# A change to a kernel

A Trainium2 kernel in Tile for eight cores. Each change is traced through the code before it is run; then its result is given, and at the end why.

## The inputs

From the reference program:

~~~python
D_MODEL = 2048
BATCH = 1
SEQ = 256
DEPTH = 2
N_MIXERS = 2
EPS = 1e-6
CONV_WIDTH = 4
SSD_EXPAND = 2
SSD_D_INNER = SSD_EXPAND * D_MODEL
SSD_HEAD_DIM = 64
SSD_HEADS = SSD_D_INNER // SSD_HEAD_DIM
SSD_GROUPS = 8
SSD_HEADS_PER_GROUP = SSD_HEADS // SSD_GROUPS
SSD_D_STATE = 128
SSD_CHUNK = 128
SSD_BC_WIDTH = SSD_GROUPS * SSD_D_STATE
SSD_CONV_DIM = SSD_D_INNER + 2 * SSD_BC_WIDTH
SSD_PROJ = SSD_D_INNER + SSD_CONV_DIM + SSD_HEADS
ML_D_INNER = 2 * D_MODEL
ML_HEADS = 8
ML_V_DIM = ML_D_INNER // ML_HEADS
ML_QK_DIM = ML_V_DIM // 2
ML_QK_WIDTH = 2 * ML_HEADS * ML_QK_DIM
ML_CHUNK = 64
ML_PROJ = ML_QK_WIDTH + 3 * ML_D_INNER + 2 * ML_HEADS
N_SSD = (DEPTH + 1) // 2
N_ML = DEPTH // 2
kernel_name = "hybrid_ssd_mlstm_adaln_trunk"
F32 = jnp.float32
~~~

The reference program's inputs, by name, type and shape, before any split over the cores:

~~~text
x: bfloat16 [1, 256, 2048]
c: bfloat16 [1, 2048]
norm_w: bfloat16 [2, 2048]
ada_w: bfloat16 [2, 2048, 6144]
ada_b: bfloat16 [2, 6144]
ssd_w_in: bfloat16 [1, 2048, 10304]
ssd_conv_w: bfloat16 [1, 4, 6144]
ssd_conv_b: bfloat16 [1, 6144]
ssd_dt_bias: bfloat16 [1, 64]
ssd_a_log: bfloat16 [1, 64]
ssd_d: bfloat16 [1, 64]
ssd_norm_w: bfloat16 [1, 4096]
ssd_w_out: bfloat16 [1, 4096, 2048]
ml_w_in: bfloat16 [1, 2048, 16400]
ml_conv_w: bfloat16 [1, 4, 4096]
ml_conv_b: bfloat16 [1, 4096]
ml_igate_b: bfloat16 [1, 8]
ml_fgate_b: bfloat16 [1, 8]
ml_norm_w: bfloat16 [1, 4096]
ml_w_out: bfloat16 [1, 4096, 2048]
final_norm_w: bfloat16 [2048]
~~~

## The kernel

This version passes the check below. Parts that the changes do not touch are left out, as marked.

~~~python
from concourse import mybir
import concourse.bass as bass
BF = mybir.dt.bfloat16
F32 = mybir.dt.float32
AF = mybir.ActivationFunctionType
ALU = mybir.AluOpType
AX = mybir.AxisListType
ALL = ("core_a", "core_b", "hbm")
GROUPS = [list(range(8))]
EPS = 1e-6
def input_shard_spec():
    return {
        "ssd_w_out": (None, ALL, None),
        "ml_w_out": (None, ALL, None),
        "ssd_norm_w": (None, ALL),
        "ml_norm_w": (None, ALL),
        "ssd_dt_bias": (None, ALL),
        "ssd_a_log": (None, ALL),
        "ssd_d": (None, ALL),
        "ml_igate_b": (None, ALL),
        "ml_fgate_b": (None, ALL),
    }
def kernel(tc, ins, outs):
# ... lines 24 to 32 left out
    with stack:
        cst = stack.enter_context(tc.sbuf_pool(name="cst", bufs=1))
# ... lines 35 to 39 left out
        def acc_t():
            return psA.tile([128, 4, 128], F32, name="acc")
        def mm_t():
            return psM.tile([128, 512], F32, name="mm")
        def sm_t():
            return psS.tile([128, 512], F32, name="sm")
        def wchunk():
            return wp.tile([128, 16, 256], BF, name="wch")
        def t_(shape, dt, name, tag=None):
            return cst.tile(shape, dt, name=name, tag=tag or name)
        def tt(out, a, b, op):
            return dve.tensor_tensor(out=out, in0=a, in1=b, op=op)
        def sts(out, a, s, op0, b, op1):
            return dve.scalar_tensor_tensor(out=out, in0=a, scalar=s, in1=b, op0=op0, op1=op1)
        ET = mybir.EngineType
# ... lines 55 to 94 left out
        def ada_bias(l):
            act.dma_start(out=rowsE[0:6, :],
                          in_=ab[l, :, ds(apid * 256, 256)].rearrange("s (j f) -> s j f", f=128))
        tiny = t_([1, 2], F32, "tiny")
        def preload(f):
            act.activation(tiny[0:1, 0:1], nhalf[0:1, 0:1], f)
        preload(AF.Silu)
        ada_bias(0)
        act.dma_start(out=rowsE[6:10, :], in_=ins["norm_w"][:, ds(apid * 256, 256)].rearrange("l (j f) -> l j f", f=128))
# ... lines 104 to 109 left out
        def load_ada(l, s, parts=4):
            w = wchunk()
            n = 16 // parts
            for h in range(parts):
                lds.append(sp.dma_start(out=w[:, n * h:n * h + n, :],
                                        in_=ada[l][:, n * h:n * h + n, ds(pid * 256 + s * 2048, 256)]))
            return w
# ... lines 117 to 121 left out
        pool.dma_start(out=rows[32:40, :], in_=cwb[:, :, ds(gpid * 128, 128)])
        pool.dma_start(out=rows[40:42, :], in_=ins["ssd_conv_b"][0, 4096:6144].rearrange("(b c) -> b c", b=2)[:, ds(gpid * 128, 128)])
        pool.dma_start(out=rows[42:46, :], in_=ins["ssd_norm_w"].rearrange("l (j f) -> (l j) f", f=128))
        xo = t_([32, 2048], BF, "xo", "eBB")
        def dep(inst, on, sync, reason):
            nm = lambda x: getattr(x, "ins", x)
            tc.add_manual_dep(nm(inst), nm(on).name, mybir.DependencyInfo(
                mybir.DependencyClass.Sync if sync else mybir.DependencyClass.NoSync, mybir.DependencyReason.DATA), reason=reason)
        Wi = ins["ssd_w_in"][0].rearrange("(k p) c -> p k c", p=128)
        Wm = ins["ml_w_in"][0].rearrange("(k p) c -> p k c", p=128)
        def load_cols(W, off, stride):
            w = wchunk()
            for h in range(4):
                lds.append(sp.dma_start(out=w[:, 4 * h:4 * h + 4, :], in_=W[:, 4 * h:4 * h + 4, ds(pid * stride + off, 256)]))
            return w
        i0 = len(lds)
        w_x = [load_cols(Wi, 4096, 512)]
        w_dt = t_([128, 16, 8], BF, "w_dt")
        sp.dma_start(out=w_dt[:], in_=Wi[:, :, ds(pid * 8 + 10240, 8)])
        w_x.append(load_cols(Wi, 4096 + 256, 512))
        ident = t_([128, 128], BF, "ident")
        dve.tensor_copy(ident[:], identf[:])
        def gemv(ps, off, w):
            for j in range(2):
                for k in range(16):
                    o = 2 * (off + j)
                    pe.matmul(ps[:, o:o + 2], w[:, k, j * 128:(j + 1) * 128], c2[:, k, :], start=(k == 0), stop=(k == 15))
        def exchange(dst, src, stream, **kw):
            with tc.collective(replica_groups=GROUPS, shared_outs=[dst], sems=1, stream=stream) as cc:
                inc = cc.remote_dma_broadcast_einops(dst, src, remote_sem=cc.sems[0], **kw)
                cc.wait_inc(cc.sems[0], inc, acquire=[dst])
                return cc.last_trigger
        def fold2(out, ps, n, bias):
            v = ps[:, 0:2 * n].rearrange("p (c two) -> p c two", two=2)
            tt(out, v[:, :, 0], bias, ALU.add)
            tt(out, out, v[:, :, 1], ALU.add)
        powx = []
        ssx = t_([128, 2], F32, "ssx")
        rx = t_([128, 2], F32, "rx")
        xTr = t_([128, 16, 256], BF, "xTr", "s2")
        xnT = [[t_([128, 8, 128], F32, "xnT%d%d" % (h, i), "n%d%d" % (h, i)) for i in range(2)] for h in range(2)]
        rbs = [t_([128, 128], F32, "rb%d" % h) for h in range(2)]
        def colscale(out, col, n=128):
            dg = t_([128, 128], F32, "dg")
            dve.tensor_scalar(out=dg[0:n, 0:n], in0=identf[0:n, 0:n], scalar1=col, scalar2=None, op0=ALU.mult)
            pe.matmul(out, onesf[0:n, :], dg[0:n, 0:n], start=True, stop=True)
        def x_square(h):
            junk = t_([128, 2048], BF, "junk", ("eAA", "eAB")[h])
            act.activation(junk[:], xt[h][:], AF.Square, accum_out=ssx[:, h:h + 1])
        def x_rstd(h):
            dve.tensor_scalar(out=ssx[:, h:h + 1], in0=ssx[:, h:h + 1], scalar1=1.0 / 2048, scalar2=EPS, op0=ALU.mult, op1=ALU.add)
            powx.append(pool.tensor_tensor(out=rx[:, h:h + 1], in0=ssx[:, h:h + 1], in1=nhalf[:], op=ALU.pow))
        def x_bc_mm(h):
            ps = sm_t()
            colscale(ps[:, 0:128], rx[:, h:h + 1])
            return ps
        def x_bcast(h):
            ps = x_bc_mm(h)
            dve.tensor_copy(rbs[h][:], ps[:, 0:128])
        def x_tr(h, kk, eng=None):
            ev = x_tr_mm(h, kk)
            ev(eng)
        def x_tr_mm(h, kk):
            ps = mm_t() if kk < 2 else acc_t()[:].rearrange("p a b -> p (a b)")
            for k2 in range(4):
                k = 4 * kk + k2
                pe.matmul(ps[:, 128 * k2:128 * k2 + 128], xt[h][:, k * 128:k * 128 + 128], ident[:], start=True, stop=True)
            v = ps[:, 0:512].rearrange("p (a b) -> p a b", a=4)
            o = xTr[:, 4 * kk:4 * kk + 4, 128 * h:128 * h + 128]
            def ev(eng):
                if eng is act:
                    act.copy(o, v)
                else:
                    dve.tensor_copy(o, v)
            return ev
        def x_norm(h, kks=range(4)):
            for kk in kks:
                tt(xnT[h][kk // 2][:, 4 * (kk % 2):4 * (kk % 2) + 4, :], xTr[:, 4 * kk:4 * kk + 4, 128 * h:128 * h + 128],
                   rbs[h][:].unsqueeze(1).to_broadcast([128, 4, 128]), ALU.mult)
        def warm_up(n):
            warm = psY.tile([128, 4, 128], F32, name="yps")
            for _ in range(n):
                pe.matmul(warm[:], ident[:], negm[:].unsqueeze(1).to_broadcast([128, 4, 128]), start=True, stop=True)
        x_tr(0, 0, dve)
        x_tr(0, 1, dve)
        cs = t_([16, 128], F32, "cs")
        act.activation(cs[:], crow[:], AF.Silu)
        x_square(0)
        xev = [x_tr_mm(0, kk) for kk in range(2, 4)]
        ps = sm_t()
        pe.matmul(ps[:, 0:16], cs[:], identf[0:16, 0:16], start=True, stop=True)
        c2 = t_([128, 16, 2], BF, "c2")
        dve.tensor_copy(c2[:, :, 0], ps[:, 0:16])
        tt(c2[:, :, 1], ps[:, 0:16], c2[:, :, 0], ALU.subtract)
        x_rstd(0)
        for ev in xev:
# ... lines 218 to 224 left out
        ps = sm_t()
# ... lines 226 to 233 left out
        fold2(m0[:], psm, 4, prm[:, 0:4])
        sts(m0[:, 2:4], m0[:, 2:4], 1.0, ALU.add, prm[:, 6:8], ALU.mult)
        trig0 = exchange(M0[:], m0[:], "m0", repeat="R p f -> S p R f")
        for p_ in powx:
            dep(trig0, p_, False, "token norms before the exchange")
        dep(lds[i0 + 3], trig0, True, "loads behind the modulation exchange")
        x_square(1)
        warm_up(2)
        xev = [x_tr_mm(1, kk) for kk in range(4)]
        warm_up(1)
        prsT = t_([128, 32], F32, "prs")
        prs = prsT[:]
# ... lines 246 to 248 left out
        def prs_make():
            ps = sm_t()
            pe.matmul(ps[:, 0:32], rows[0:64, :], ident[0:64, 16:48], start=True, stop=True)
            pe.matmul(ps[:, 32:40], onesb[0:1, :], brow[0:1, 16:24], start=True, stop=True)
            for i in range(2):
                pe.matmul(ps[0:8, 40 + i:41 + i], brow[0:1, 8 * i:8 * i + 8], onesb[0:1, 0:1], start=True, stop=True)
            dve.tensor_copy(prsT[:], ps[:, 0:32])
            dve.tensor_copy(hb[:], ps[:, 32:40])
            dve.tensor_copy(hcol[:], ps[0:8, 40:42])
        def dg_build(js, eng):
            return [eng.tensor_scalar(out=dgx[:, j, k, :], in0=ident[:], scalar1=prs[:, 4 * k + j:4 * k + j + 1], scalar2=None, op0=ALU.mult)
                    for j in js for k in range(4)]
# ... lines 261 to 266 left out
        def load_wout(name):
            Wo = ins[name][0].rearrange("(k p) d -> p k d", p=128)
            res = []
            for i in range(2):
                w = wp.tile([128, 4, 1024], BF, name="wch")
                for h in range(4):
                    lds.append(sp.dma_start(out=w[:, h, :], in_=Wo[:, h, 1024 * i:1024 * i + 1024]))
                res.append(w)
            return res
        w_o1 = load_wout("ssd_w_out")
        w_a1 = [load_ada(0, 2)] + [load_ada(1, s) for s in range(2)]
        iq = len(lds)
# ... lines 279 to 294 left out
        DI = t_([128, 8, 128], BF, "DI")
        def di_make():
            for h in range(8):
                dve.tensor_scalar(out=DI[:, h, :], in0=ident[:], scalar1=hb[:, h:h + 1], scalar2=None, op0=ALU.mult)
        xres = t_([128, 16, 32], BF, "xres")
        hT = [t_([128, 16, 128], BF, "hT_%d" % h, "hT%d" % h) for h in range(2)]
        def make_h(h, engs, ks=range(16)):
            last = None
            for k in ks:
# ... lines 304 to 306 left out
                if eng is act:
                    act.activation(o, xnT[h][k // 8][:, k % 8, :], AF.Identity, scale=M0[:, r, 2 + j:3 + j], bias=M0[:, r, j:j + 1])
                else:
                    x_ = eng.tensor_scalar(out=o, in0=xnT[h][k // 8][:, k % 8, :], scalar1=M0[:, r, 2 + j:3 + j],
                                           scalar2=M0[:, r, j:j + 1], op0=ALU.mult, op1=ALU.add)
# ... lines 312 to 316 left out
        HE = [dve, dve, pool, dve, dve, dve, pool, dve, act, dve, dve, pool, dve, act, dve, act]
# ... lines 318 to 322 left out
        def dt_mm():
            psd = sm_t()
            psc = psd[:, 256:258]
            for k in range(16):
                pe.matmul(psd[0:40, 0:256], aWb[:, k, :], xTr[:, k, :], start=(k == 0), stop=(k == 15))
            for k in range(16):
                pe.matmul(psc[0:8, 0:2], w_dt[:, k, :], sh2[:, k, :], start=(k == 0), stop=(k == 15))
            return psd, psc
# ... lines 331 to 337 left out
        ares = t_([8, 2, 256], F32, "ares", "cvq")
        na3 = t_([72, 256], BF, "na3", "xb")
        def proj(w, h_of, mid=None):
            ps = acc_t()
            for j in range(2):
                for k in range(16):
                    pe.matmul(ps[:, j, :], w[:, k, 128 * j:128 * j + 128], h_of(k), start=(k == 0), stop=(k == 15))
                if mid is not None and j == 0:
                    mid()
            return ps[:, 0:2, :]
        def h1(h):
            return lambda k: hT[h][:, k, :]
        bc = t_([128, 2, 256], BF, "bc")
        xs = t_([128, 2, 512], BF, "xs")
        xdt = t_([128, 2, 512], BF, "xdt")
        gTs = [t_([128, 4, 128], BF, "gT%d" % h) for h in range(2)]
        fbs = [t_([128, 128], F32, "fb%d" % h) for h in range(2)]
        Md = {}
        Ed = {}
        BLK = {"AA": (0, 0), "AB": (0, 1), "BB": (1, 1)}
        def dt_rest(psd, psc):
            act.copy(dlo[:], psd[32:40, 0:256])
            tt(dtc[:], psc[0:8, 0:1], hcol[:, 0:1], ALU.add)
            tt(dtc[:], psc[0:8, 1:2], dtc[:], ALU.add)
            tt(dlo[:], psd[0:8, 0:256], dlo[:], ALU.add)
            for t in range(2):
                tt(dlo[:, 128 * t:128 * t + 128], dlo[:, 128 * t:128 * t + 128], rbs[t][0:8, :], ALU.mult)
            act.activation(dtr[:], dlo[:], AF.Softplus, bias=dtc[:])
            preload(AF.Exp)
        def av_make():
            dve.tensor_scalar(out=avr[:], in0=dtr[:], scalar1=Acol[:], scalar2=-1.0, op0=ALU.mult, op1=ALU.mult)
            dve.tensor_tensor_scan(out=acs[:], data0=ones8[:], data1=avr[:], initial=0.0, op0=ALU.mult, op1=ALU.add)
            dve.tensor_copy(a3[0:8, :], acs[:])
            tt(ares[:, 0, :], acs[:], a3[0:8, :], ALU.subtract)
            dve.tensor_copy(amid[:], ares[:, 0, :])
            dve.tensor_copy(a3[32:40, :], ares[:, 0, :])
            tt(ares[:, 1, :], ares[:, 0, :], amid[:], ALU.subtract)
            dve.tensor_copy(a3[64:72, :], ares[:, 1, :])
            dve.tensor_scalar(out=na3[:], in0=a3[:], scalar1=-1.0, scalar2=None, op0=ALU.mult)
        def dts_make():
            ps = sm_t()
            for t in range(2):
                pe.matmul(ps[:, 8 * t:8 * t + 8], dtr[:, 128 * t:128 * t + 128], identf[0:8, 0:8], start=True, stop=True)
            dve.tensor_copy(dts[:], ps[:, 0:16].rearrange("p (t h) -> p t h", t=2))
        def e_blk(nm):
            sb, tb = BLK[nm]
            E_ = t_([128, 8, 128], F32, "E" + nm, "e" + nm)
            for q in range(2):
                ps = mm_t()
                v = ps[:].rearrange("p (a b) -> p a b", a=4)
                pe.matmul(v, na3[:, 128 * sb:128 * sb + 128], i3[:, 4 * q:4 * q + 4].unsqueeze(2).to_broadcast([72, 4, 128]),
                          start=True, stop=False, skip_group_check=True)
                for i in range(4):
                    h = 4 * q + i
                    pe.matmul(v[:, i, :], i3[:, h:h + 1].to_broadcast([72, 128]), a3[:, 128 * tb:128 * tb + 128],
                              start=False, stop=(i == 3 and sb != tb), skip_group_check=True)
                if sb == tb:
                    pe.matmul(v, ident[:], negm[:].unsqueeze(1).to_broadcast([128, 4, 128]),
                              start=False, stop=True, skip_group_check=True)
                act.activation(E_[:, 4 * q:4 * q + 4, :], v, AF.Exp)
            Ed[nm] = E_
        def xres_make():
            ps = mm_t()
            for k in range(16):
                pe.matmul(ps[:, 32 * k:32 * k + 32], xo[:, 128 * k:128 * k + 128], ident[0:32, 0:32], start=True, stop=True)
            act.copy(xres[:].rearrange("p a b -> p (a b)"), ps[:])
        def rms_col(pcol, extra=None):
            col = t_([128, 1], F32, "rcol")
            if extra is None:
                dve.tensor_scalar(out=col[:], in0=pcol, scalar1=1.0 / 512, scalar2=EPS, op0=ALU.mult, op1=ALU.add)
            else:
                sts(col[:], pcol, 1.0 / 512, ALU.mult, extra, ALU.add)
            pool.tensor_tensor(out=col[:], in0=col[:], in1=nhalf[:], op=ALU.pow)
            return col
        def conv(out, src, t0, w, b, n=128):
            dve.tensor_scalar(out=out[0], in0=src[0][:, t0:t0 + n], scalar1=w[0][0], scalar2=b[0], op0=ALU.mult, op1=ALU.add)
            dve.tensor_scalar(out=out[1], in0=src[1][:, t0:t0 + n], scalar1=w[1][0], scalar2=b[1], op0=ALU.mult, op1=ALU.add)
            for k in range(1, 4):
                for i in range(2):
                    sts(out[i], src[i][:, t0 + k:t0 + k + n], w[i][k], ALU.mult, out[i], ALU.add)
        def s_x(i, h, mid=None):
            ps = proj(w_x[i], h1(h), mid)
            act.copy(xpre[:, 2 * i:2 * i + 2, 3 + 128 * h:131 + 128 * h], ps)
        def s_xconv(h):
            t0 = 128 * h
            pc = mm_t()
            pe.matmul(pc[:], onesb[0:1, :], brow[0:1, 24:536], start=True, stop=False, skip_group_check=True)
            for j in range(4):
                for k in range(4):
                    pe.matmul(pc[:, 128 * j:128 * j + 128], xpre[:, j, t0 + k:t0 + k + 128], dgx[:, j, k, :],
                              start=False, stop=(j == 3 and k == 3), skip_group_check=True)
            act.activation(xs[:, h, :], pc[:], AF.Silu)
        def s_xdt(h):
            tt(xdt[:, h, :].rearrange("p (h c) -> p h c", h=8), xs[:, h, :].rearrange("p (h c) -> p h c", h=8),
               dts[:, h, :].unsqueeze(2).to_broadcast([128, 8, 64]), ALU.mult)
        def s_bc(h):
            t0 = 128 * h
            ps = proj(w_bc, h1(h))
            act.copy(xpre[:, 4:6, 3 + t0:131 + t0], ps)
        def s_bcconv():
            cv = t_([128, 2, 256], F32, "cvbc", "cvq")
            conv([cv[:, b, :] for b in range(2)], [xpre[:, 4 + b] for b in range(2)], 0,
                 [[prs[:, 16 + 4 * b + k:17 + 4 * b + k] for k in range(4)] for b in range(2)], [prs[:, 24 + b:25 + b] for b in range(2)], 256)
            act.activation(bc[:], cv[:], AF.Silu)
        def s_cb(h, only=None):
            t0 = 128 * h
            for nm in ([only] if only else ["AA"] if h == 0 else ["AB", "BB"]):
                sb = BLK[nm][0]
                pc = mm_t()
                pe.matmul(pc[:, 0:128], bc[:, 0, 128 * sb:128 * sb + 128], bc[:, 1, t0:t0 + 128], start=True, stop=True)
                cb = t_([128, 128], F32, "cb" + nm)
                dve.tensor_copy(cb[:], pc[:, 0:128])
                M = t_([128, 8, 128], BF, "M" + nm)
                for q in range(2):
                    tt(M[:, 4 * q:4 * q + 4, :], Ed[nm][:, 4 * q:4 * q + 4, :], cb[:].unsqueeze(1).to_broadcast([128, 4, 128]), ALU.mult)
                Md[nm] = M
        st = {}
        def s_y(h):
            yps = psY.tile([128, 4, 128], F32, name="yps")
            st["y"] = yps
            for j in range(4):
                for hh in range(2):
                    hd = 2 * j + hh
                    o = yps[64 * hh:64 * hh + 64, j, :]
                    c = slice(64 * hd, 64 * hd + 64)
                    pe.matmul(o, xs[:, h, c], DI[:, hd, :], start=True, stop=False, skip_group_check=True)
                    if h == 0:
                        pe.matmul(o, xdt[:, 0, c], Md["AA"][:, hd, :], start=False, stop=True, skip_group_check=True)
                    else:
                        pe.matmul(o, xdt[:, 0, c], Md["AB"][:, hd, :], start=False, stop=False, skip_group_check=True)
                        pe.matmul(o, xdt[:, 1, c], Md["BB"][:, hd, :], start=False, stop=True, skip_group_check=True)
        def s_z(i, h):
            if i == 0:
                st["sz%d" % h] = t_([128, 4, 128], F32, "sz%d" % h, ("sz", "n10")[h])
            act.activation(st["sz%d" % h][:, 2 * i:2 * i + 2, :], proj(w_z[i], h1(h)), AF.Silu)
        def s_gate(i, h):
            if i == 0:
                st["sq"] = t_([128, 4, 128], BF, "sq")
                st["pss"] = sm_t()
            sz, sq, pss, yps = st["sz%d" % h], st["sq"], st["pss"], st["y"]
            s = slice(2 * i, 2 * i + 2)
            tt(sz[:, s, :], yps[:, s, :], sz[:, s, :], ALU.mult)
            act.activation(sq[:, s, :], sz[:, s, :], AF.Square)
            tt(gTs[h][:, s, :], sz[:, s, :], prs[:, 26 + 2 * i:28 + 2 * i].unsqueeze(2).to_broadcast([128, 2, 128]), ALU.mult)
        def s_ss(i):
            for j in range(2 * i, 2 * i + 2):
                pe.matmul(st["pss"][:, 0:1], st["sq"][:, j, :], onesb[:, 0:1], start=(j == 0), stop=(j == 3))
        def fscale(extra=None):
            return fscale2(rms_col(st["pss"][:, 0:1], extra))
        def fscale2(col):
            dg = t_([128, 128], F32, "dg")
            dve.tensor_scalar(out=dg[:], in0=identf[:], scalar1=col[:], scalar2=None, op0=ALU.mult)
            return dg
        def fbcast(fb, dg):
            pb = sm_t()
            pe.matmul(pb[:, 0:128], onesf[:], dg[:], start=True, stop=True)
            dve.tensor_copy(fb[:], pb[:, 0:128])
        obfs = {}
        def o_mm(w_o, y, kk):
            ps = acc_t()
            for k2 in range(4):
                k = 4 * kk + k2
                w = w_o[k // 8]
                c = (k % 8) * 128
                for j in range(4):
                    pe.matmul(ps[:, k2, :], w[:, j, c:c + 128], y[:, j, :], start=(j == 0), stop=(j == 3))
            return ps
        def o_ev(ps, fb, kk):
            if kk == 0:
                st["obf"] = t_([128, 8, 16, 16], BF, "obf", "n00")
            tt(st["obf"][:, :, 4 * kk:4 * kk + 4, :].rearrange("p s k t -> p k s t"),
               ps[:].rearrange("p k (s t) -> p k s t", s=8),
               fb[:].rearrange("p (s t) -> p s t", s=8).unsqueeze(1).to_broadcast([128, 4, 8, 16]), ALU.mult)
        def o_send(tag):
            rcv = t_([128, 8, 256], BF, "rcv", "n01")
            st["trig"] = exchange(rcv[:], st["obf"][:].rearrange("p s k t -> p s (k t)"), tag, rearrange="R p S f -> S p R f")
            return rcv
        def g_ev(ps, fb, kk):
            if kk == 0:
                st["obf"] = t_([128, 2, 8, 8, 16], BF, "obf", "n00")
                st["rcv"] = t_([128, 2, 8, 128], BF, "rcv", "n01")
            for k2 in range(4):
                k = 4 * kk + k2
                sts(st["obf"][:, k // 8, :, k % 8, :], ps[:, k2, :].rearrange("p (s t) -> p s t", s=8), M2[:, k // 2, k % 2:k % 2 + 1],
                    ALU.mult, fb[:].rearrange("p (s t) -> p s t", s=8), ALU.mult)
        def g_send(tag, i):
            exchange(st["rcv"][:, i], st["obf"][:, i].rearrange("p s k t -> p s (k t)"), tag + str(i), rearrange="R p S f -> S p R f")
        def g_sum0(h):
            ps = mm_t()
            for i in range(2):
                pe.matmul(ps[:, 0:256], ident[:], x1s[h][:, i].rearrange("p k t -> p (k t)"), start=(i == 0), stop=False, skip_group_check=True)
            return ps
        def g_sum(ps, rcv, i):
            for r in range(8):
                pe.matmul(ps[:, 128 * i:128 * i + 128], ident[:], rcv[:, i, r, :], start=False, stop=(r == 7), skip_group_check=True)
        def o_sum(rcv, tag, on_pe):
            if not on_pe:
                sm = t_([128, 256], F32, "psum_" + tag, "rsum")
                dve.tensor_reduce(out=sm[:], in_=rcv[:].rearrange("p r f -> p f r"), axis=AX.X, op=ALU.add)
                return sm[:]
            ps = mm_t()
            for r in range(8):
                pe.matmul(ps[:, 0:256], ident[:], rcv[:, r, :], start=(r == 0), stop=(r == 7))
            return ps[:, 0:256]
        mg = t_([128, 2], F32, "mg")
        MG = t_([128, 8, 2], F32, "MG")
        m1 = t_([128, 4], F32, "m1")
        M1 = t_([128, 8, 4], F32, "M1")
        m2 = t_([128, 2], F32, "m2")
        M2 = t_([128, 8, 2], F32, "M2")
        x1 = [t_([128, 16, 16], F32, "x1_%d" % h) for h in range(2)]
        hT2 = t_([128, 2, 8, 256], BF, "hT2", "s1")
        hT2n = t_([128, 16, 256], BF, "hT2n", "s2")
        def v4(ap):
            return ap.rearrange("p (r j) t -> p r j t", r=8)
        def v3(ap):
            return ap.rearrange("p a b -> p (a b)")
        def mf(M):
            return M.unsqueeze(3).to_broadcast([128, 8, 2, 16])
        def prm2_make():
            ps = sm_t()
            pe.matmul(ps[:, 0:32], rows2[:], ident[0:64, 0:32], start=True, stop=True)
            p2 = t_([128, 32], F32, "prm2")
            dve.tensor_copy(p2[:], ps[:, 0:32])
            return p2
        def mod_gate0():
            ps = sm_t()
            gemv(ps, 0, w_a1[0])
            fold2(mg[:], ps, 2, prm[:, 4:6])
            exchange(MG[:], mg[:], "mg", repeat="R p f -> S p R f")
        def mod_1(i):
            if i == 0:
                st["pm"] = sm_t()
            gemv(st["pm"], 2 * i, w_a1[1 + i])
            if i == 1:
                fold2(m1[:], st["pm"], 4, prm2[:, 0:4])
                sts(m1[:, 2:4], m1[:, 2:4], 1.0, ALU.add, prm[:, 8:10], ALU.mult)
                exchange(M1[:], m1[:], "m1", repeat="R p f -> S p R f")
        def b_x1(h, P1):
            X = x1[h]
            tt(v4(X[:]), P1.rearrange("p (r j t) -> p r j t", r=8, j=2), mf(MG[:]), ALU.mult)
            tt(X[:], X[:], xres[:, :, 16 * h:16 * h + 16], ALU.add)
            sqo = t_([128, 16, 16], BF, "sqo")
            act.activation(sqo[:], X[:], AF.Square)
            st["sqo"] = sqo
        def b_ss():
            pss = sm_t()
            for k in range(16):
                pe.matmul(pss[0:16, 0:1], st["sqo"][:, k, :], onesb[:, 0:1], start=(k == 0), stop=(k == 15))
            col = t_([16, 1], F32, "col16")
            dve.tensor_scalar(out=col[:], in0=pss[0:16, 0:1], scalar1=1.0 / 2048, scalar2=EPS, op0=ALU.mult, op1=ALU.add)
            pool.tensor_tensor(out=col[:], in0=col[:], in1=nhalf[0:16, :], op=ALU.pow)
            st["col"] = col
        def b_h2(h):
            xa = t_([128, 16, 16], F32, "xa")
            pb = sm_t()
            colscale(pb[:, 0:16], st["col"][:], 16)
            tt(xa[:], x1[h][:], pb[:, 0:16].unsqueeze(1).to_broadcast([128, 16, 16]), ALU.mult)
            hown = t_([128, 16, 16], BF, "hown")
            tt(v4(xa[:]), v4(xa[:]), mf(M1[:, :, 2:4]), ALU.mult)
            tt(v4(hown[:]), v4(xa[:]), mf(M1[:, :, 0:2]), ALU.add)
            return exchange(hT2[:, h], v3(hown[:]), "h2%d" % h, repeat="R p f -> S p R f")
        def b_nat(h, engs):
            for k in range(0, 16, 2):
                eng = engs[k // 2 % len(engs)]
                (eng.copy if eng is act else eng.tensor_copy)(
                    hT2n[:, k:k + 2, 128 * h:128 * h + 128].rearrange("p k (r t) -> p k r t", r=8),
                    hT2[:, h, :, 16 * k:16 * k + 32].rearrange("p r (k t) -> p k r t", k=2))
        dg = t_([128, 128], F32, "dg")
        dve.tensor_scalar(out=dg[:], in0=identf[:], scalar1=rx[:, 1:2], scalar2=None, op0=ALU.mult)
        xev[0](dve)
        xev[1](dve)
        def ptt(out, a, b, op):
            return pool.tensor_tensor(out=out, in0=a, in1=b, op=op)
        ptt(aW[:].rearrange("p (r j) c -> p r j c", j=2), w_dt[:].rearrange("p (r j) c -> p r j c", j=2),
            M0[:, :, 2:4].unsqueeze(3).to_broadcast([128, 8, 2, 8]), ALU.mult)
        pool.tensor_copy(aWb[:, :, 0:8], aW[:])
        ptt(aWb[:, :, 32:40], aW[:], aWb[:, :, 0:8], ALU.subtract)
        pool.tensor_copy(sh2[:, :, 0].rearrange("p (r j) -> p r j", j=2), M0[:, :, 0:2])
        ptt(sh2[:, :, 1].rearrange("p (r j) -> p r j", j=2), M0[:, :, 0:2], sh2[:, :, 0].rearrange("p (r j) -> p r j", j=2), ALU.subtract)
        rb_ps = sm_t()
        s_x(0, 0, lambda: pe.matmul(rb_ps[:, 0:128], onesf[:], dg[:], start=True, stop=True))
        dve.tensor_copy(rbs[1][:], rb_ps[:, 0:128])
        x_norm(1)
        psd, psc = dt_mm()
        ph = make_h(1, [act, pool, act, pool, act, pool, act, dve, dve, act, dve, pool, dve, dve, dve, dve])
        prs_make()
        preload(AF.Exp)
        act.activation(Acol[:], hcol[:, 1:2], AF.Exp)
        preload(AF.Softplus)
        for i_ in dg_build([0, 1], pool):
            dep(i_, ph, False, "h first")
        def late(**kw):
            dep(pool.dma_start(**kw), ph, False, "h first")
# ... lines 632 to 649 left out
        sel8 = t_([8, 16, 8], BF, "sel8")
        dve.tensor_copy(sel8[:], ident[0:8, 0:8].unsqueeze(1).to_broadcast([8, 16, 8]))
        s_x(1, 1)
        dts_make()
        dg_build([2, 3], dve)
        s_bc(0)
        e_blk("AA")
        xres_make()
        s_bc(1)
        di_make()
        e_blk("AB")
        e_blk("BB")
        preload(AF.Silu)
        s_bcconv()
        s_xconv(0)
        s_z(0, 0)
        s_cb(0)
        s_xdt(0)
        s_xconv(1)
        s_cb(1, "AB")
        s_z(1, 0)
        s_y(0)
        s_gate(0, 0)
        s_gate(1, 0)
        s_z(0, 1)
        s_ss(0)
        s_ss(1)
        dg = fscale()
        p0 = o_mm(w_o1, gTs[0], 0)
        fbcast(fbs[0], dg)
        o_ev(p0, fbs[0], 0)
        for kk in range(1, 4):
            p0 = o_mm(w_o1, gTs[0], kk)
            o_ev(p0, fbs[0], kk)
        rcvA = o_send("x1a")
        dep(lds[iv - 4], st["trig"], True, "loads behind the exchange")
        prm2 = prm2_make()
        mod_gate0()
        s_xdt(1)
        s_cb(1, "BB")
        mod_1(0)
        mod_1(1)
        s_y(1)
        s_gate(0, 1)
        P1A = o_sum(rcvA, "x1a", True)
        b_x1(0, P1A)
        s_z(1, 1)
        b_ss()
        s_gate(1, 1)
        s_ss(0)
        s_ss(1)
        col = rms_col(st["pss"][:, 0:1])
        tg = b_h2(0)
        dep(lds[iz - 6], tg, True, "loads behind the exchange")
        p0 = o_mm(w_o1, gTs[1], 0)
        dg = fscale2(col)
        p1 = o_mm(w_o1, gTs[1], 1)
        fbcast(fbs[1], dg)
        o_ev(p0, fbs[1], 0)
        p0 = p1
        o_ev(p0, fbs[1], 1)
        for kk in range(2, 4):
            p0 = o_mm(w_o1, gTs[1], kk)
            o_ev(p0, fbs[1], kk)
        rcvB = o_send("x1b")
        wg = t_([128, 16, 2], BF, "wg")
        for i in range(2):
            dve.tensor_copy(wg[:, :, i:i + 1], wgr[:, :, ds(vpid + 8 * i, 1)])
        gb = t_([128, 2], F32, "gb")
        ps = sm_t()
        pe.matmul(ps[:, 0:2], onesb[0:1, :], gbr[0:1, :], start=True, stop=True)
        dve.tensor_copy(gb[:], ps[:, 0:2])
        dve.tensor_scalar(out=gb[:, 1:2], in0=gb[:, 1:2], scalar1=-1.0, scalar2=None, op0=ALU.mult)
        gcol = t_([128, 2, 2], F32, "gcol")
        uc = t_([128, 2], F32, "uc")
        MtA = t_([1, 2, 128], F32, "MtA")
        nMt = t_([1, 2, 128], F32, "nMt")
        nFM = t_([1, 2, 128], F32, "nFM")
        EE = {nm: t_([128, 128], F32, "EE" + nm) for nm in BLK}
        PP = {nm: t_([128, 128], BF, "PP" + nm) for nm in BLK}
        em = t_([128, 2], F32, "em")
        mx = t_([128, 2, 2], F32, "mx")
        qpre = t_([128, 4, 259], BF, "qpre", "xpre")
        dve.memset(qpre[:, :, 0:3], 0.0)
        qkT = t_([128, 4, 256], BF, "qkT", "MAA")
        vb = t_([128, 2, 512], BF, "vb", "MAB")
        yTs = [t_([128, 4, 128], BF, "yT%d" % h, "gT%d" % h) for h in range(2)]
        fb2 = [t_([128, 128], F32, "fbm%d" % h, "fb%d" % h) for h in range(2)]
        def h2(h):
            return lambda k: hT2[:, h, :, 16 * k:16 * k + 16]
        def nms(h):
            return ["AA"] if h == 0 else ["AB", "BB"]
        def m_qk(i, h):
            t0 = 128 * h
            ps = proj((w_q, w_k)[i], h2(h))
            act.copy(qpre[:, 2 * i:2 * i + 2, 3 + t0:131 + t0], ps)
        def m_gates(h):
            t0 = 128 * h
            pg = sm_t()
            for k in range(16):
                pe.matmul(pg[:, 0:2], hT2n[:, k, t0:t0 + 128], wg[:, k, :], start=(k == 0), stop=(k == 15))
            dve.tensor_scalar(out=gcol[:, h, 0:1], in0=pg[:, 0:1], scalar1=gb[:, 0:1], scalar2=None, op0=ALU.add)
            act.activation(gcol[:, h, 1:2], pg[:, 1:2], AF.Softplus, scale=-1.0, bias=gb[:, 1:2])
        def m_scan(h):
            pr = sm_t()
            pe.matmul(pr[0:1, 0:128], gcol[:, h, 1:2], tri[:, 0:128], start=True, stop=False)
            if h:
                pe.matmul(pr[0:1, 0:128], gcol[:, 0, 1:2], onesf[:], start=False, stop=False)
            pe.matmul(pr[0:1, 0:128], gcol[:, h, 0:1], identf[:], start=False, stop=True)
            pe.matmul(pr[0:1, 128:256], gcol[:, h, 1:2], tri[:, 0:128], start=True, stop=(h == 0))
            if h:
                pe.matmul(pr[0:1, 128:256], gcol[:, 0, 1:2], onesf[:], start=False, stop=True)
            pe.matmul(pr[:, 256:257], tri[:, 0:128], gcol[:, h, 1:2], start=True, stop=False)
            if h:
                pe.matmul(pr[:, 256:257], onesf[:], gcol[:, 0, 1:2], start=False, stop=False)
            pe.matmul(pr[:, 256:257], identf[:], gcol[:, h, 0:1], start=False, stop=True)
            dve.tensor_tensor_scan(out=MtA[:, h, :], data0=zeror[:], data1=pr[0:1, 0:128],
                                   initial=(0.0 if h == 0 else MtA[:, 0, 127:128]), op0=ALU.max, op1=ALU.max)
            dve.tensor_copy(uc[:, h:h + 1], pr[:, 256:257])
            dve.tensor_scalar(out=nMt[:, h, :], in0=MtA[:, h, :], scalar1=-1.0, scalar2=None, op0=ALU.mult)
            tt(nFM[:, h, :], pr[0:1, 128:256], MtA[:, h, :], ALU.subtract)
        def m_E(h):
            pE = sm_t()
            for i, nm in enumerate(nms(h)):
                diag = BLK[nm][0] == BLK[nm][1]
                o = pE[:, 128 * i:128 * i + 128]
                pe.matmul(o, onesf[0:1, :], nMt[:, h, :], start=True, stop=not diag, skip_group_check=True)
                if diag:
                    pe.matmul(o, ident[:], negm[:], start=False, stop=True, skip_group_check=True)
            pe.matmul(pE[:, 256:257], nFM[:, h, :], onesf[0:1, 0:1], start=True, stop=True)
            for i, nm in enumerate(nms(h)):
                act.activation(EE[nm][:], pE[:, 128 * i:128 * i + 128], AF.Exp, bias=uc[:, BLK[nm][0]:BLK[nm][0] + 1])
            act.activation(em[:, h:h + 1], pE[:, 256:257], AF.Exp)
        def m_conv(h, ii):
            t0 = 128 * h
            if ii[0] == 0:
                st["cv"] = t_([128, 4, 128], F32, "cvq")
            col = lambda i, k: prm2[:, 6 + 8 * (i // 2) + 2 * k + i % 2:7 + 8 * (i // 2) + 2 * k + i % 2]
            conv([st["cv"][:, i, :] for i in ii], [qpre[:, i] for i in ii], t0,
                 [[col(i, k) for k in range(4)] for i in ii], [prm2[:, 22 + i:23 + i] for i in ii])
        def m_silu(h):
            t0 = 128 * h
            act.activation(qkT[:, :, t0:t0 + 128], st["cv"][:], AF.Silu)
        def m_S(h):
            t0 = 128 * h
            pS = mm_t()
            for i, nm in enumerate(nms(h)):
                sb = BLK[nm][0]
                for j in range(2):
                    pe.matmul(pS[:, 128 * i:128 * i + 128], qkT[:, 2 + j, 128 * sb:128 * sb + 128], qkT[:, j, t0:t0 + 128],
                              start=(j == 0), stop=(j == 1))
            for i, nm in enumerate(nms(h)):
                sts(PP[nm][:], pS[:, 128 * i:128 * i + 128], 1.0 / 16, ALU.mult, EE[nm][:], ALU.mult)
        def m_v(i, h):
            t0 = 128 * h
            ps = acc_t()
            for k in range(16):
                pe.matmul(ps[:, 0:2, :].rearrange("p a b -> p (a b)"), hT2n[:, k, t0:t0 + 128], w_v[i][:, k, :], start=(k == 0), stop=(k == 15))
            act.mul(vb[:, h, 256 * i:256 * i + 256], ps[:, 0:2, :].rearrange("p a b -> p (a b)"), 0.5)
        def m_num(h):
            nm_ = nms(h)
            pd = sm_t()
            for i, nm in enumerate(nm_):
                pe.matmul(pd[:, 0:1], PP[nm][:], onesb[:, 0:1], start=(i == 0), stop=(i == len(nm_) - 1))
            nps = psY.tile([128, 4, 128], F32, name="yps")
            st["n"] = nps
            for j in range(4):
                c = slice(128 * j, 128 * j + 128)
                for i, nm in enumerate(nm_):
                    pe.matmul(nps[:, j, :], vb[:, BLK[nm][0], c], PP[nm][:], start=(i == 0), stop=(i == len(nm_) - 1))
            m = mx[:, h, :]
            dve.tensor_copy(m[:, 0:1], pd[:, 0:1])
            sts(m[:, 0:1], m[:, 0:1], -1.0, ALU.mult, m[:, 0:1], ALU.max)
            tt(m[:, 0:1], m[:, 0:1], em[:, h:h + 1], ALU.max)
            sts(m[:, 1:2], m[:, 0:1], EPS, ALU.mult, m[:, 0:1], ALU.mult)
        def m_om(i, h):
            if i == 0:
                st["og"] = t_([128, 4, 128], F32, "og", "sz")
            act.activation(st["og"][:, 2 * i:2 * i + 2, :], proj(w_og[i], h2(h)), AF.Tanh, scale=0.5)
        def m_o(i, h):
            if i == 0:
                st["gn%d" % h] = t_([128, 4, 128], F32, "gn%d" % h, ("MBB", "eAB")[h])
                st["sq"] = t_([128, 4, 128], BF, "sq")
                st["pss"] = sm_t()
            og, gn, sq = st["og"], st["gn%d" % h], st["sq"]
            s = slice(2 * i, 2 * i + 2)
            sts(v3(og[:, s, :]), v3(og[:, s, :]), 1.0, ALU.add, v3(st["n"][:, s, :]), ALU.mult)
            act.activation(sq[:, s, :], og[:, s, :], AF.Square)
            tt(gn[:, s, :], og[:, s, :], prm2[:, 26 + 2 * i:28 + 2 * i].unsqueeze(2).to_broadcast([128, 2, 128]), ALU.mult)
        def m_z(i, h):
            if i == 0:
                st["szm"] = t_([128, 4, 128], F32, "szm", "eAA")
            s = slice(2 * i, 2 * i + 2)
            ps = proj(w_mz[i], h2(h))
            act.activation(st["szm"][:, s, :], ps, AF.Silu)
            tt(yTs[h][:, s, :], st["gn%d" % h][:, s, :], st["szm"][:, s, :], ALU.mult)
        def mod_2():
            ps = sm_t()
            gemv(ps, 0, w_g1)
            fold2(m2[:], ps, 2, prm2[:, 4:6])
            exchange(M2[:], m2[:], "m2", repeat="R p f -> S p R f")
        fin = [t_([128, 8, 256], BF, "fin%d" % h, "n1%d" % h) for h in range(2)]
        ov = outs[0][0].rearrange("(h r t) (b d) -> h (t b) r d", h=2, t=16, b=8)
        fnw = t_([128, 256], BF, "fnw")
        x1s = [t_([128, 2, 16, 16], BF, "x1s%d" % h, ("xs", "xdt")[h]) for h in range(2)]
        def x1_split(h):
            pool.tensor_copy(x1s[h][:, 0], x1[h][:])
            pool.tensor_tensor(out=x1s[h][:, 1], in0=x1[h][:], in1=x1s[h][:, 0], op=ALU.subtract)
        def f_x2(h, P2):
            X = P2.rearrange("p (k t) -> p k t", k=16)
            sqf = t_([128, 16, 16], F32, "sqf")
            act.activation(sqf[:], X, AF.Square)
            xb = t_([128, 2, 16, 8], BF, "xb")
            st["xb"] = xb
            for f in range(2):
                dve.tensor_copy(xb[:, f].rearrange("p t b -> p b t"),
                                                          X.rearrange("p (b f) t -> p f b t", f=2)[:, f])
            ss = t_([128, 16], F32, "ss")
            dve.tensor_reduce(out=ss[:], in_=sqf[:].rearrange("p k t -> p t k"), axis=AX.X, op=ALU.add)
            ss8 = t_([128, 16, 8], F32, "ss8")
            st["ss8"] = ss8
            dve.tensor_copy(ss8[:], ss[:].unsqueeze(2).to_broadcast([128, 16, 8]))
        def f_mm():
            xb = st["xb"]
            pf = mm_t()
            for f in range(2):
                pe.matmul(pf[:, 128 * f:128 * f + 128], xb[:, f].rearrange("p t b -> p (t b)"), ident[:], start=True, stop=True)
            pss = sm_t()
            pe.matmul(pss[:, 0:1], st["ss8"][:].rearrange("p a b -> p (a b)"), onesf[:, 0:1], start=True, stop=True)
            r2 = t_([128, 1], F32, "r2")
            dve.tensor_scalar(out=r2[:], in0=pss[:, 0:1], scalar1=1.0 / 2048, scalar2=EPS, op0=ALU.mult, op1=ALU.add)
            pool.tensor_tensor(out=r2[:], in0=r2[:], in1=nhalf[:], op=ALU.pow)
            fo = t_([128, 256], BF, "fo")
            st["fo"] = fo
            sts(fo[:], pf[:, 0:256], r2[:], ALU.mult, fnw[:], ALU.mult)
        def f_send(h):
            exchange(fin[h][:], st["fo"][:], "fin%d" % h, repeat="R p f -> S p R f")
        def f_out(h):
            for i in range(2):
                (sp, act)[i].dma_start(out=ov[h, :, 4 * i:4 * i + 4, :], in_=fin[h][:, 4 * i:4 * i + 4, :])
        preload(AF.Softplus)
        warm_up(2)
        b_nat(0, [dve, act, dve, pool])
        m_qk(0, 0)
        m_qk(1, 0)
        P1B = o_sum(rcvB, "x1b", True)
        b_x1(1, P1B)
        m_gates(0)
        m_conv(0, [0, 1])
        b_ss()
        preload(AF.Exp)
        m_om(0, 0)
        tg = b_h2(1)
        dep(lds[io - 3], tg, True, "loads behind the exchange")
        m_conv(0, [2, 3])
        m_scan(0)
        m_om(1, 0)
        m_E(0)
        preload(AF.Silu)
        m_silu(0)
        m_v(0, 0)
        m_v(1, 0)
        b_nat(1, [pool])
        m_S(0)
        m_qk(0, 1)
        m_num(0)
        m_o(0, 0)
        m_o(1, 0)
        preload(AF.Softplus)
        m_qk(1, 1)
        m_gates(1)
        s_ss(0)
        s_ss(1)
        col = rms_col(st["pss"][:, 0:1], mx[:, 0, 1:2])
        m_conv(1, [0, 1])
        dgA = fscale2(col)
        m_z(0, 0)
        m_scan(1)
        fbcast(fb2[0], dgA)
        m_z(1, 0)
        preload(AF.Exp)
        m_E(1)
        m_conv(1, [2, 3])
        preload(AF.Silu)
        m_silu(1)
        m_v(0, 1)
        m_v(1, 1)
        m_S(1)
        m_om(0, 1)
        m_num(1)
        m_om(1, 1)
        m_o(0, 1)
        m_o(1, 1)
        mod_2()
        for h in range(2):
            x1_split(h)
        for kk in range(4):
            p0 = o_mm(w_o2, yTs[0], kk)
            g_ev(p0, fb2[0], kk)
            if kk % 2:
                g_send("x2a", kk // 2)
        rcvA = st["rcv"]
        s_ss(0)
        s_ss(1)
        dgB = fscale(mx[:, 1, 1:2])
        m_z(0, 1)
        ps = sm_t()
        pe.matmul(ps[:, 0:256], sel8[:].rearrange("p a b -> p (a b)"), fnr[:], start=True, stop=True)
        dve.tensor_copy(fnw[:], ps[:, 0:256])
        fbcast(fb2[1], dgB)
        m_z(1, 1)
        P2 = g_sum0(0)
        g_sum(P2, rcvA, 0)
        g_sum(P2, rcvA, 1)
        f_x2(0, P2[:, 0:256])
        for kk in range(4):
            p0 = o_mm(w_o2, yTs[1], kk)
            g_ev(p0, fb2[1], kk)
            if kk % 2:
                g_send("x2b", kk // 2)
            if kk == 1:
                f_mm()
                f_send(0)
        rcvB = st["rcv"]
        P2 = g_sum0(1)
        warm_up(4)
        g_sum(P2, rcvB, 0)
        warm_up(4)
        f_out(0)
        g_sum(P2, rcvB, 1)
        f_x2(1, P2[:, 0:256])
        f_mm()
        f_send(1)
        f_out(1)
~~~

## The check

Each version is built for the chip and then run in the instruction-level simulator with its race detector on. The run must end, and the outputs must be finite and agree with the reference within bounds. A version can fail by a data race, a semaphore race, a deadlock, NaN or inf, wrong values, a read of memory that it has not written, or a refusal by the build. The simulator fills memory that was never written with NaN and refuses most reads of bytes that still belong to an earlier tile. Tile gives a tile its slot at its first write; tiles of one tag take their slots in the order in which the code first writes them, while other ready work may be reordered; a deadlock over slots is found when the kernel is built.

## Change 1, to the kernel above

~~~diff
--- before.py
+++ after.py
@@ -162,7 +162,7 @@
         xnT = [[t_([128, 8, 128], F32, "xnT%d%d" % (h, i), "n%d%d" % (h, i)) for i in range(2)] for h in range(2)]
         rbs = [t_([128, 128], F32, "rb%d" % h) for h in range(2)]
         def colscale(out, col, n=128):
-            dg = t_([128, 128], F32, "dg")
+            dg = t_([n, n], F32, "dg%d" % n if n < 128 else "dg")
             dve.tensor_scalar(out=dg[0:n, 0:n], in0=identf[0:n, 0:n], scalar1=col, scalar2=None, op0=ALU.mult)
             pe.matmul(out, onesf[0:n, :], dg[0:n, 0:n], start=True, stop=True)
         def x_square(h):
@@ -512,14 +512,14 @@
             rcv = t_([128, 8, 256], BF, "rcv", "n01")
             st["trig"] = exchange(rcv[:], st["obf"][:].rearrange("p s k t -> p s (k t)"), tag, rearrange="R p S f -> S p R f")
             return rcv
-        def g_ev(ps, fb, kk):
+        def g_ev(ps, kk):
             if kk == 0:
                 st["obf"] = t_([128, 2, 8, 8, 16], BF, "obf", "n00")
                 st["rcv"] = t_([128, 2, 8, 128], BF, "rcv", "n01")
-            for k2 in range(4):
-                k = 4 * kk + k2
-                sts(st["obf"][:, k // 8, :, k % 8, :], ps[:, k2, :].rearrange("p (s t) -> p s t", s=8), M2[:, k // 2, k % 2:k % 2 + 1],
-                    ALU.mult, fb[:].rearrange("p (s t) -> p s t", s=8), ALU.mult)
+            r = 2 * kk
+            tt(st["obf"][:, kk // 2, :, 4 * (kk % 2):4 * (kk % 2) + 4, :].rearrange("p s k t -> p k s t"),
+               ps[:].rearrange("p k (s t) -> p k s t", s=8),
+               M2[:, r:r + 2, :].rearrange("p r j -> p (r j)").unsqueeze(2).unsqueeze(3).to_broadcast([128, 4, 8, 16]), ALU.mult)
         def g_send(tag, i):
             exchange(st["rcv"][:, i], st["obf"][:, i].rearrange("p s k t -> p s (k t)"), tag + str(i), rearrange="R p S f -> S p R f")
         def g_sum0(h):
@@ -691,19 +691,19 @@
         mod_1(1)
         s_y(1)
         s_gate(0, 1)
+        s_z(1, 1)
         P1A = o_sum(rcvA, "x1a", True)
-        b_x1(0, P1A)
-        s_z(1, 1)
-        b_ss()
         s_gate(1, 1)
         s_ss(0)
         s_ss(1)
         col = rms_col(st["pss"][:, 0:1])
+        b_x1(0, P1A)
+        p0 = o_mm(w_o1, gTs[1], 0)
+        b_ss()
+        dg = fscale2(col)
+        p1 = o_mm(w_o1, gTs[1], 1)
         tg = b_h2(0)
         dep(lds[iz - 6], tg, True, "loads behind the exchange")
-        p0 = o_mm(w_o1, gTs[1], 0)
-        dg = fscale2(col)
-        p1 = o_mm(w_o1, gTs[1], 1)
         fbcast(fbs[1], dg)
         o_ev(p0, fbs[1], 0)
         p0 = p1
@@ -842,7 +842,11 @@
             s = slice(2 * i, 2 * i + 2)
             ps = proj(w_mz[i], h2(h))
             act.activation(st["szm"][:, s, :], ps, AF.Silu)
-            tt(yTs[h][:, s, :], st["gn%d" % h][:, s, :], st["szm"][:, s, :], ALU.mult)
+        def m_y(i, h):
+            s = slice(2 * i, 2 * i + 2)
+            gn = st["gn%d" % h]
+            tt(gn[:, s, :], gn[:, s, :], fb2[h][:].unsqueeze(1).to_broadcast([128, 2, 128]), ALU.mult)
+            tt(yTs[h][:, s, :], gn[:, s, :], st["szm"][:, s, :], ALU.mult)
         def mod_2():
             ps = sm_t()
             gemv(ps, 0, w_g1)
@@ -862,7 +866,7 @@
             xb = t_([128, 2, 16, 8], BF, "xb")
             st["xb"] = xb
             for f in range(2):
-                dve.tensor_copy(xb[:, f].rearrange("p t b -> p b t"),
+                (act.copy if h == 0 else dve.tensor_copy)(xb[:, f].rearrange("p t b -> p b t"),
                                                           X.rearrange("p (b f) t -> p f b t", f=2)[:, f])
             ss = t_([128, 16], F32, "ss")
             dve.tensor_reduce(out=ss[:], in_=sqf[:].rearrange("p k t -> p t k"), axis=AX.X, op=ALU.add)
@@ -888,22 +892,21 @@
             for i in range(2):
                 (sp, act)[i].dma_start(out=ov[h, :, 4 * i:4 * i + 4, :], in_=fin[h][:, 4 * i:4 * i + 4, :])
         preload(AF.Softplus)
-        warm_up(2)
         b_nat(0, [dve, act, dve, pool])
         m_qk(0, 0)
         m_qk(1, 0)
         P1B = o_sum(rcvB, "x1b", True)
         b_x1(1, P1B)
         m_gates(0)
+        preload(AF.Exp)
         m_conv(0, [0, 1])
+        m_om(0, 0)
+        m_scan(0)
         b_ss()
-        preload(AF.Exp)
-        m_om(0, 0)
+        m_conv(0, [2, 3])
+        m_om(1, 0)
         tg = b_h2(1)
         dep(lds[io - 3], tg, True, "loads behind the exchange")
-        m_conv(0, [2, 3])
-        m_scan(0)
-        m_om(1, 0)
         m_E(0)
         preload(AF.Silu)
         m_silu(0)
@@ -927,6 +930,8 @@
         m_scan(1)
         fbcast(fb2[0], dgA)
         m_z(1, 0)
+        m_y(0, 0)
+        m_y(1, 0)
         preload(AF.Exp)
         m_E(1)
         m_conv(1, [2, 3])
@@ -945,7 +950,7 @@
             x1_split(h)
         for kk in range(4):
             p0 = o_mm(w_o2, yTs[0], kk)
-            g_ev(p0, fb2[0], kk)
+            g_ev(p0, kk)
             if kk % 2:
                 g_send("x2a", kk // 2)
         rcvA = st["rcv"]
@@ -956,20 +961,21 @@
         ps = sm_t()
         pe.matmul(ps[:, 0:256], sel8[:].rearrange("p a b -> p (a b)"), fnr[:], start=True, stop=True)
         dve.tensor_copy(fnw[:], ps[:, 0:256])
-        fbcast(fb2[1], dgB)
-        m_z(1, 1)
         P2 = g_sum0(0)
         g_sum(P2, rcvA, 0)
+        fbcast(fb2[1], dgB)
         g_sum(P2, rcvA, 1)
+        m_y(0, 1)
         f_x2(0, P2[:, 0:256])
+        m_z(1, 1)
+        f_mm()
+        f_send(0)
+        m_y(1, 1)
         for kk in range(4):
             p0 = o_mm(w_o2, yTs[1], kk)
-            g_ev(p0, fb2[1], kk)
+            g_ev(p0, kk)
             if kk % 2:
                 g_send("x2b", kk // 2)
-            if kk == 1:
-                f_mm()
-                f_send(0)
         rcvB = st["rcv"]
         P2 = g_sum0(1)
         warm_up(4)
~~~

### Trace

1. The hunks, in order.
- `colscale`: for n < 128 its tile becomes `[n, n]` under tag "dg16". The 128 form keeps tag "dg".
- `g_ev`: loses `fb`. Four `sts` become one `tt` over PSUM `ps`, `M2` and `obf` (tag "n00").
- First-half order: `s_z(1, 1)` goes before `o_sum`, `b_x1(0)` after `rms_col`, and `o_mm` 0 and 1 with `fscale2` before `b_h2(0)`. Tags touched include "dg", "rcol", "sqo" and the acc, mm and sm banks.
- `m_z`/`m_y`: the `yTs` write moves into `m_y`, which first scales `gn` by `fb2[h]` in place.
- `f_x2`: for h = 0, `act.copy` writes `xb`.
- Second half: one `warm_up(2)` (psY) is dropped. `preload(AF.Exp)`, `m_om`, `m_scan(0)`, `b_ss`, `m_conv` and `b_h2(1)` are reordered.
- `m_y(0, 0)` and `m_y(1, 0)` follow `m_z(1, 0)`, and the `g_ev` calls change.
- Tail: `fbcast(fb2[1], …)`, `m_z(1, 1)`, `f_mm` and `f_send(0)` move, and the `m_y(·, 1)` calls are added.

2. `colscale`. The n = 16 caller is `b_h2`: `colscale(pb[:, 0:16], st["col"][:], 16)`. The tile is `[16, 16]` F32, 64 bytes a partition. `dg[0:16, 0:16]` is the whole tile, `identf[0:16, 0:16]` matches it, and `scalar1` is `[16, 1]`. The matmul contracts 16 partitions of `onesf[0:16, :]` and gives `[128, 16]`. The other caller uses n = 128 and gets the old tile. Growth is one small slot; the total cannot be formed here.

3. Is the new tag needed, and is it sufficient? The new order runs `dg = fscale2(col)` (tag "dg", bufs=1), then `b_h2(0)`, then `fbcast(fbs[1], dg)`. Under one tag, the `colscale` tile would wait for the `fbcast` matmul. It could also hold that slot against later work. With "dg16" the two slots are separate, so no wait links them. The second use, in `b_h2(1)`, waits only for the first `colscale` matmul. This closes.

4. `g_ev` indices. The old scale was `M2[:, k // 2, k % 2]` with k = 4kk + k2.
- kk = 0: r = 0, and flattened rows 0..1 give k = 0..3.
- kk = 1: r = 2 gives k = 4..7. The destination is `obf[:, 0, :, 4:8, :]`.
- kk = 3: r = 6 gives k = 12..15. The destination is `obf[:, 1, :, 4:8, :]`, and old k // 8 = 1, k % 8 = 4..7 agree.

`M2[:, r:r + 2, :]` is contiguous, so "(r j)" merges to `[128, 4]` and broadcasts to `[128, 4, 8, 16]`. The output viewed as p k s t has three free dims, the same form `o_ev` builds. Only `ps` is in PSUM, so the limit of one PSUM tensor input, which the Trainium skill's PSUM page states, is kept.

5. Is the token scale still applied once? `fb` varies with the token and is constant over partitions. The product with `w_o2` contracts channels, so scaling `yTs` per token equals scaling the result. `m_y` does `tt(gn, gn, fb2[h] …)` once per half i, on slices 0:2 and 2:4, then multiplies by `szm` into `yTs[h]`. Neither half is scaled twice, and `g_ev` no longer scales. The statistic comes from `sq`, filled from `og` in `m_o`, so it is unaffected. Only bf16 rounding shifts.

6. `m_y` inputs for h = 0. `fbcast(fb2[0], dgA)` precedes `m_z(1, 0)`, and both `m_y` calls follow it. `gn0` (tag "MBB") was written by `m_o(0, 0)` and `m_o(1, 0)`. `szm` halves come from `m_z(0, 0)` and `m_z(1, 0)`. `st["szm"]` is replaced only in `m_z(0, 1)`, after `m_y(1, 0)`. `o_mm(w_o2, yTs[0], …)` comes later. All reads have writers.

7. `m_y` inputs for h = 1. `m_z(0, 1)` writes `szm[0:2]`; `fbcast(fb2[1], dgB)` comes between the `g_sum` calls; `m_y(0, 1)` comes next. `m_z(1, 1)` writes `szm[2:4]` before `m_y(1, 1)`. The `o_mm` loop on `yTs[1]` starts after both. `dgB` holds "dg" until `fbcast`. Between them run `m_z(0, 1)`, the `fnw` matmul, `g_sum0` and the first `g_sum`, none of which takes "dg".

8. First-half order. `s_gate(1, 1)` needs `sz1[2:4]`, and `s_z(1, 1)` now precedes it. P1A sits in an mm bank from `o_sum` to `b_x1`; `s_gate`, `s_ss` and `rms_col` take no mm tile. `col` ("rcol") lives from `rms_col` to `fscale2`; `b_ss` uses "col16". `st["sqo"]` is written by `b_x1` before `b_ss`. `p0` and `p1` are two acc tiles live together, as they already were before `fbcast`; `b_ss` and `b_h2` draw only sm tiles. Those sm tiles (`pss`, `pss`, `pb`, `pb`) are each read by VectorE without needing a later one.

9. `dep(lds[iz - 6], tg, …)`. Could the load wait on a `tg` that now waits on that load? `o_mm` 0 and 1 read `w_o1[0]`, loaded by `load_wout("ssd_w_out")` ahead of `iq`. The definition of `iz` is left out. Nothing feeding `b_h2(0)` by data reads `o_mm`'s result, so no data cycle arises.

10. `dep(lds[io - 3], tg, …)` with `m_om(1, 0)` now ahead of `b_h2(1)`. If the held load belongs to `w_og[1]`, the chain is `tg`, load, `m_om(1, 0)` matmuls. Would PE then block `b_h2`'s `colscale`? `b_h2(1)` reads `st["col"]`, `x1[1]` and `M1`, never `m_om`'s result. Its slots are sm, "dg16", "xa" and "hown", while `m_om` holds an acc slot and "sz". By data and slots, then, the graph has no cycle. The line fixing `io` is left out, so this stays the least certain point.

11. Rest of the second half. `m_scan(0)` needs `gcol` from `m_gates(0)`, which precedes it. `m_conv(0, [0, 1])` creates `st["cv"]` before `[2, 3]`, and `m_silu(0)` follows both. `m_om(0, 0)` creates "og" before `m_om(1, 0)`. `m_E(0)` follows `m_scan(0)`. Each preload is an activation that writes only `tiny`, which nobody reads. The removed `warm_up` wrote a tile nobody reads, so no wait of substance leaves with it.

12. Tail. P2 (mm) is finished by `g_sum(P2, rcvA, 1)`, then read by `f_x2(0)`. `act.copy` reads PSUM and writes SBUF bf16, with out and in both p b t, which is legal on ScalarE. `f_mm` reads `xb`, `ss8` and `fnw`, all written earlier; `f_x2(1)` retakes "xb" only later. `fin[0]` in "n10" follows `sz1`, long finished. `fin0` is now triggered before `x2b0` on every core alike, each with its own stream name and `cc.sems[0]`. `rcvA` is fully read before `g_ev` retakes "n01".

13. No certain fault emerges. The riskiest new access is `b_h2(0)` running while `dg` is live, closed by `"dg%d" % n if n < 128 else "dg"`. Behind it stands the hidden `io` load in step 10. The forecast is that the version passes.

Verdict before the run: it passes the check (chance of passing: 85 in 100).

### Result

The version passed the check.

## Why change 1 passed

A near version deadlocked:

~~~text
concourse.bass_interp.DeadlockException: Deadlock detected!
Tile rcv_2300 (needed by I-2321, InstRemoteDMABroadcastHostgenTriggerAnt from kernel.py::150) is waiting for a slot of tag 'n01' of pool 'cst' (bufs=1); all of that tag's slots are held by rcv_1531.
Tile dg_1477 (needed by I-1478, InstTensorScalarPtr from kernel.py::166) is waiting for a slot of tag 'dg' (without tag= or offset=, a tile's tag is its name) of pool 'cst' (bufs=1); all of that tag's slots are held by dg_1456.
If the tiles on a line above must be live at the same time, raise bufs= for their tag or give some of them another tag.
[cut]
~~~

From that version to this one:

~~~diff
--- before.py
+++ after.py
@@ -163,5 +163,5 @@
         rbs = [t_([128, 128], F32, "rb%d" % h) for h in range(2)]
         def colscale(out, col, n=128):
-            dg = t_([128, 128], F32, "dg")
+            dg = t_([n, n], F32, "dg%d" % n if n < 128 else "dg")
             dve.tensor_scalar(out=dg[0:n, 0:n], in0=identf[0:n, 0:n], scalar1=col, scalar2=None, op0=ALU.mult)
             pe.matmul(out, onesf[0:n, :], dg[0:n, 0:n], start=True, stop=True)
~~~

It could most easily have broken where `b_h2(0)` now stands between `dg = fscale2(col)` and `fbcast(fbs[1], dg)`. The line that holds it is `dg = t_([n, n], F32, "dg%d" % n if n < 128 else "dg")`: `b_h2` calls `colscale` with n = 16 and so takes tag "dg16".

The near version differs only there: `colscale` took "dg", in `cst` with bufs=1. Its message has `dg_1477` waiting for the slot held by `dg_1456`. The waiting line, `kernel.py::166`, is by the hunk's count the `tensor_scalar` of `colscale`, so `dg_1477` is `colscale`'s tile; the repair renames only the n = 16 call, in `b_h2`, and the "dg" tile written last before `b_h2(0)` is `fscale2`'s. `dg_1456` is read last by the matmul in `fbcast`. That matmul first-writes `pb = sm_t()`, whose tag "sm" is also that of the `pb` in `b_h2`. By the check's rule, tiles of one tag are first written in code order, so `fbcast` must follow `colscale`'s matmul, which needs `dg_1477`: a cycle. The message is cut and does not print this link. The `rcv_2300` line is likely downstream, since `rcv_1531` is then never released.

In the kernel before the change, `tg = b_h2(0)` preceded `dg = fscale2(col)`, so one slot sufficed.

On a chip. No chip run of this version is shown, and a pass in the simulator leaves that open.

The trace in hindsight. Step 3 decided it: it saw that under one tag `colscale` "would wait for the `fbcast` matmul", and that "dg16" removes that wait. It left the cycle half drawn, since the return edge is the order of first writes under tag "sm"; step 13 still names this access and the closing line. Recounted: `kk` = 3 gives r = 6 and k = 12..15; `o_mm` 0 and 1 use k = 0..7, so `w_o1[0]` only. Steps 9 and 10 rested on the left-out `iz` and `io`; the pass settles both doubts for the build and simulator.

To carry over. When reordering moves a call that writes a bufs=1 tag between another tile's write and its last read under that tag, check whether that last read must follow work that needs the moved tile, for example because it also first-writes a tile of a second tag after the moved call's own; if so, give the moved tile its own tag or raise bufs= for the shared tag.
